# A change to a kernel

A Trainium2 kernel in raw Bass. Each change is traced through the code before it is run; then its result is given, and at the end why.

## The inputs

From the reference program:

~~~python
D_MODEL = 1024
BATCH = 1
SEQ = 256
DEPTH = 1
MEM_LEN = 256
EPS = 1e-6
S5_WIDTH = 512
S5_GROUP = 16
S5_GROUPS = S5_WIDTH // S5_GROUP
S5_STATE = 64
SGU_WIDTH = 1024
SGU_HEADS = 8
SGU_HEAD_DIM = SGU_WIDTH // SGU_HEADS
CHUNK = 128
XATTN_HEADS = 4
XATTN_HEAD_DIM = D_MODEL // XATTN_HEADS
D_FF = ((8 * D_MODEL // 3 + 255) // 256) * 256
OFF_U = S5_WIDTH
OFF_V = OFF_U + SGU_WIDTH
OFF_GA = OFF_V + SGU_WIDTH
OFF_GB = OFF_GA + D_MODEL
IN_COLS = OFF_GB + D_MODEL
DEPTH_2 = 2
GRID_W = 64
CTX_LEN = 256
HEAD_DIM = 64
BRANCH_WIDTH = D_MODEL // 2
FOURIER_GROUP_DIM = 64
FOURIER_GROUPS = BRANCH_WIDTH // FOURIER_GROUP_DIM
CONV_WIDTH = BRANCH_WIDTH
CONV_KERNEL = 31
GQA_Q_HEADS = BRANCH_WIDTH // HEAD_DIM
GQA_GROUP = 4
GQA_KV_HEADS = GQA_Q_HEADS // GQA_GROUP
DIFF_QK_DIM = HEAD_DIM
DIFF_V_DIM = 2 * HEAD_DIM
DIFF_HEADS = BRANCH_WIDTH // DIFF_V_DIM
N_BRANCH = 4
FFN_HIDDEN = -(-8 * D_MODEL // (3 * 256)) * 256
ROPE_BASE = 10000.0
Q_BLOCK = 128
LN_EPS = 1e-5
def setup_inputs(seed=0):
    out = dict(first_inputs(seed))
    for name, value in second_inputs(seed + 1).items():
        if name != "x":
            out[name + "_2"] = value
    return out
def setup_inputs(seed=0):
    import zlib
    import numpy as np
    out = dict(_drawn_inputs(seed))
    spreads = {}
    factors = {'mix_norm_g': 4.762,
     's5_lam_re': 8.0,
     's5_lam_im': 3.506,
     's5_log_step': 3.547,
     's5_b_re': 4.925,
     's5_b_im': 4.935,
     's5_c_re': 4.946,
     's5_c_im': 4.872,
     'sgu_ln_g': 8.0,
     'sgu_ln_b': 8.0,
     'sgu_bias': 7.574,
     'xattn_norm_g': 8.0,
     'mem_norm_g': 8.0,
     'ffn_norm_g': 3.892,
     'norm_mix_2': 8.0,
     'conv_b_2': 8.0,
     'conv_ln_g_2': 8.0,
     'conv_ln_b_2': 8.0,
     'q_norm_2': 8.0,
     'k_norm_2': 8.0,
     'lam_q1_2': 4.222,
     'lam_k1_2': 3.076,
     'lam_q2_2': 3.802,
     'lam_k2_2': 5.47,
     'diff_norm_2': 8.0,
     'norm_ffn_2': 6.851,
     'final_norm_2': 2.904}
    for name, (base, spread) in spreads.items():
        noise = np.random.default_rng([zlib.crc32(name.encode()), seed]).standard_normal(out[name].shape)
        drawn = base * np.exp(spread * noise) if base else spread * noise
        out[name] = __import__('jax').numpy.asarray(drawn.astype(out[name].dtype))
    for name, factor in factors.items():
        out[name] = (out[name] * factor).astype(out[name].dtype)
    return out
~~~

## The kernel

This version passes the check below. Parts that the changes do not touch are left out, as marked.

~~~python
from contextlib import ExitStack
import concourse.bass as bass
from concourse import mybir
import numpy as np
F32 = mybir.dt.float32
F32R = mybir.dt.float32r
ALU = mybir.AluOpType
ACT = mybir.ActivationFunctionType
AX = mybir.AxisListType
P = 128
T = 256
D = 1024
# ... lines 13 to 29 left out
UNIT = 2048
RAW = 4
REST = 2
# ... lines 33 to 36 left out
    at = 0
# ... lines 38 to 44 left out
NVEC = _place_columns()
FFN_BEHIND = {"c0": ("", "c0"), "x1": ("x1",)}
def schedule():
    s = [("glu", 1), ("gate_a", 4), ("proj_a", 2), ("gate_b", 4), ("proj_b", 4),
         ("out", 4), ("mem_q", 4), ("mem_o", 4)]
    def feed_forward(pre):
        return [(pre + "ffn_up", 22), (pre + "ffn_down", 11)]
    for p in ("c0", "x0", "c1", "x1"):
        if p == "c1":
            s += [(p + "kv", 1), (p + "dk", 2)] + feed_forward("x0") + [(p + "dv", 2)]
        else:
            s += [(p + k, n) for k, n in (
                ("conv_u", 2), ("conv_g", 2), ("four", 2), ("q", 2), ("kv", 1), ("dq", 2), ("dk", 2), ("dv", 2),
                ("gate0", 4), ("proj0", 2), ("gate1", 4), ("proj1", 2), ("gate3", 4), ("proj3", 2),
                ("gate2", 4), ("proj2", 2), ("out", 4))]
        for pre in FFN_BEHIND.get(p, ()):
            s += feed_forward(pre)
    return s
ROW_KIND = ("proj_a", "ffn_down")
BANKS = {"proj0": ((0, 1), (2, 3)), "gate1": ((0,), (1,), (2,), (0,)), "proj1": ((1, 2), (0, 1)),
         "gate3": ((2,), (0,), (1,), (2,)), "proj3": ((0, 1), (2, 0)), "gate2": ((1,), (2,), (0,), (1,)),
         "proj2": ((2, 3), (0, 1))}
BRANCHES = ("0", "1", "3", "2")
def row_kind(name):
    return name in ROW_KIND or name[2:] in ROW_KIND
FIRST, COUNT, BANK_USES, BANK_AFTER, UNIT_USES = {}, {}, {}, {}, {}
def _number_units():
    at, uses = 0, [0] * 4
    for name, n in schedule():
        FIRST[name], COUNT[name], BANK_USES[name] = at, n, list(uses)
        at += n
        if name[2:] in BANKS:
            for k, banks in enumerate(BANKS[name[2:]]):
                UNIT_USES[name, k] = [(b, uses[b]) for b in banks]
                uses = [x + (b in banks) for b, x in enumerate(uses)]
        elif row_kind(name):
            uses = [x + 1 for x in uses]
        elif name == "glu":
            uses = [uses[0] + 1, uses[1] + 1, uses[2], uses[3]]
        else:
            uses = [x + (n - b + 3) // 4 for b, x in enumerate(uses)]
        BANK_AFTER[name] = list(uses)
    return at
UNITS = _number_units()
def early_order():
    fill = [("zu", 0), ("zu", 1)] + [(name, k) for name in ("mem_k", "mem_v", "zv") for k in range(4)] + [("zu", 2), ("zu", 3)]
    start = [("ada", 0), ("ada", 1), ("xa", 0), ("xa", 1), ("ada", 2), ("ada", 3)]
    scan, a = [], 4
    for b, n in enumerate((4, 3, 3, 4, 3, 3, 4, 4)):
        ada = [("ada", a + i) for i in range(n)]
        scan.append((fill[2 * b:2 * b + 1] + ada[:n - 2] + (fill[2 * b + 1:2 * b + 2] if b < 7 else []), ada[n - 2:]))
        a += n
    return start, scan, fill[-1:]
EARLY_START, EARLY_SCAN, EARLY_END = early_order()
EARLY = EARLY_START + [x for parts in EARLY_SCAN for part in parts for x in part] + EARLY_END
EARLY_AT = {x: i for i, x in enumerate(EARLY)}
DENSE_AT = {x: i for i, x in enumerate([x for x in EARLY if x[0] != "ada"])}
def early_slot(i):
    return (i + 4 - len(EARLY) % 4) % 4
EARLY_LANDED = [sum(early_slot(i) == slot for i in range(len(EARLY))) for slot in range(4)]
MID = range(32, 40)
FILL_ADA = range(40, 48)
MID_BEFORE = {("gate_a", 2): (0,), ("proj_a", 1): (1,), ("gate_b", 1): (2,), ("gate_b", 3): (3,), ("proj_b", 2): (4,),
# ... lines 108 to 113 stand in the diff
    def plus(self, k):
        return Unit(self.first + k, self.turn)
    def count(self, k=0):
        return self.first + 4 * self.turn + k
    def quarter(self):
        return self.first // 4 + 1 + EARLY_LANDED[self.first % 4] + self.turn
def build(nc, t, out, consts):
    ctx = ExitStack()
    with ctx:
        def sb(name, shape, dt=F32):
            return ctx.enter_context(nc.sbuf_tensor(name, shape, dt))
        def sem(name):
            return ctx.enter_context(nc.semaphore(name))
        raw = sb("raw", [P, RAW, UNIT])
        over = ExitStack()
        with over:
            s5h = over.enter_context(nc.sbuf_tensor("s5h", [P, 8192], F32))
        w_high = sb("w_high", [P, RAW, UNIT], F32R)
        over = ExitStack()
        with over:
            s5z = over.enter_context(nc.sbuf_tensor("s5z", [P, 4096], F32))
        w_rest = sb("w_rest", [P, REST, UNIT], F32R)
        ahead_of_n = sb("ahead_of_n", [P, 48])
        over = ExitStack()
        with over:
            n_mem = over.enter_context(nc.sbuf_tensor("n_mem", [P, DC, T], F32))
            n_x = over.enter_context(nc.sbuf_tensor("n_x", [P, DC, T], F32))
        n_high = sb("n_high", [P, DC, T], F32R)
        n_rest = sb("n_rest", [P, DC, T], F32R)
        behind_n = sb("behind_n", [P, 208])
        over = ExitStack()
        with over:
            hx = over.enter_context(nc.sbuf_tensor("hx", [P, DC, T], F32))
            hc = over.enter_context(nc.sbuf_tensor("hc", [P, DC, T], F32))
# ... lines 148 to 153 stand in the diff
        kv_r = sb("kv_r", [P, 5632], F32R)
        ident = sb("ident", [P, P])
        dft64 = sb("dft64", [P, 2 * P])
        rope = sb("rope", [P, 2, T])
        over = ExitStack()
        with over:
            ada_rows = over.enter_context(nc.sbuf_tensor("ada_rows", [P, LAYERS, P], F32))
        qd_r = sb("qd_r", [P, T], F32R)
        b_ada = sb("b_ada", [P, LAYERS, 48])
        swap = sb("swap", [P, P])
        dup = sb("dup", [P, 2, P])
        pair_ones = sb("pair_ones", [P, P])
        ones = sb("ones", [P, P])
        masks = sb("masks", [P, 4])
        cols = sb("cols", [P, NVEC])
        cols2 = sb("cols2", [P, 6])
        tapc = sb("tapc", [P, LAYERS, TAPS * HC])
        mod = sb("mod", [P, LAYERS, 96])
        modg = sb("modg", [P, LAYERS, 2, 2, DC])
        silu_c = sb("silu_c", [P, DC, 2])
        flat = sb("flat", [P, 3])
        lam = sb("lam", [P, LAYERS, 8])
        stats = sb("stats", [P, 2, 8])
        soft = sb("soft", [P, 4, 4])
        q_scale = behind_n[:, 0:16].rearrange("p (a h) -> p a h", a=2)
        rstd = sb("rstd", [P, T])
        m = sb("m", [P, DC, T])
        gate = sb("gate", [P, DC, T])
        rope_sign = behind_n[:, 16:17]
        halves = [m[:, 0:HC, :], m[:, HC:DC, :]]
        over = ExitStack()
        with over:
            hid_high = over.enter_context(nc.sbuf_tensor("hid_high", [P, FC, T], F32R))
            hid_rest = over.enter_context(nc.sbuf_tensor("hid_rest", [P, FC, T], F32R))
        over = ExitStack()
        with over:
            b_high = over.enter_context(nc.sbuf_tensor("b_high", [P, HC, T], F32R))
            again = ExitStack()
            with again:
                b_sq = again.enter_context(nc.sbuf_tensor("b_sq", [P, HC, T], F32))
            b_rest = over.enter_context(nc.sbuf_tensor("b_rest", [P, HC, T], F32R))
            again = ExitStack()
            with again:
                work = again.enter_context(nc.sbuf_tensor("work", [P, 9216], F32))
            work_r = over.enter_context(nc.sbuf_tensor("work_r", [P, 9216], F32R))
        over = ExitStack()
        with over:
            b_land = over.enter_context(nc.sbuf_tensor("b_land", [P, 2048], F32))
        over = ExitStack()
        with over:
            s5w = over.enter_context(nc.sbuf_tensor("s5w", [P, 11264], F32))
        dft256 = work[:, 0:1024].rearrange("p (s l k) -> p s l k", s=2, l=2)
        conv_in = work[:, 1024:1024 + HC * (T + 2 * PAD)].rearrange("p (c t) -> p c t", c=HC)
        acc = work[:, 2176:3200].rearrange("p (c t) -> p c t", c=HC)
        qk = work[:, 3200:4480].rearrange("p (c t) -> p c t", c=HC + 1)
        dq = work[:, 4480:5504].rearrange("p (c t) -> p c t", c=HC)
        t1 = work[:, 5504:6784].rearrange("p (c t) -> p c t", c=HC + 1)
        t2 = work[:, 6784:8064].rearrange("p (c t) -> p c t", c=HC + 1)
        oT = work[:, 8064:9088].rearrange("p (c t) -> p c t", c=HC)
        og = work[:, 0:1024].rearrange("p (c t) -> p c t", c=HC)
        zu = work[:, 0:2048].rearrange("p (c t) -> p c t", c=DC)
        zv = work[:, 2048:4096].rearrange("p (a n) -> p a n", a=2)
        o_mem = work[:, 2048:4096].rearrange("p (c t) -> p c t", c=DC)
        out_high, out_rest = (work_r[:, i:i + 2048].rearrange("p (c t) -> p c t", c=DC) for i in (0, 2048))
# ... lines 218 to 250 left out
        tab_c = [s5a(0).rearrange(q4, r=4), s5a(2).rearrange(q4, r=4)]
        tab_s = [s5a(1).rearrange(q4, r=4), s5a(3).rearrange(q4, r=4)]
        yb_high, yb_rest = hid_high[:, 0:DC, :], work_r[:, 2048:4096].rearrange("p (c t) -> p c t", c=DC)
        zset = [(m[:, 0:4, :], gate[:, 0:4, :], s5a(4).rearrange(q4, r=4), s5a(5).rearrange(q4, r=4)),
                [s5z[:, 1024 * i:1024 * (i + 1)].rearrange(q4, r=4) for i in range(4)]]
        z_re, z_im = m[:, 4:8, :], gate[:, 4:8, :]
        BT = s5w[:, 0:2048].rearrange("p (i n k) -> p i n k", i=2, n=8)
        CT = s5w[:, 6144:8192].rearrange("p (i n k) -> p i n k", i=2, n=8)
        powers = s5h[:, 6144:8192].rearrange("p (i h n k) -> p i h n k", i=2, h=2, n=TILES)
        lo_c, hi_c, lo_s, hi_s = (powers[:, i, h] for i in range(2) for h in range(2))
        s5c = kv[:, 5120:5280].rearrange("p (i n) -> p i n", i=5)
        doubled = kv[:, 4096:4608].rearrange("p (i k h n) -> p i k h n", i=2, k=4, h=2)
        squared = kv[:, 4608:4672].rearrange("p (i n) -> p i n", i=2)
        xaT, xaR, yT = hc[:, 0:4, :], hc[:, 4:8, :], hc[:, 4:8, :]
        bblk = s5z[:, 0:2048].rearrange("p (i n g c) -> p i n g c", i=2, n=TILES, g=2)
        braw = s5z[:, 2048:3072].rearrange("p (i n c) -> p i n c", i=2, n=TILES)
        bbar = s5z[:, 3072:4096].rearrange("p (i n c) -> p i n c", i=2, n=TILES)
        btmp = work[:, 8192:8704].rearrange("p (n c) -> p n c", n=TILES)
        craw = work[:, 4096:5120].rearrange("p (i n k) -> p i n k", i=2, n=8)
        cblk = work[:, 6144:8192].rearrange("p (i n g k) -> p i n g k", i=2, n=8, g=2)
        rows = s5h[0:TILES, 4096:4096 + 16 * P].rearrange("p (i k) -> p i k", i=16)
        L = ctx.enter_context(nc.psum_tensor("L", [P, 4, 512], F32))
        M = ctx.enter_context(nc.psum_tensor("M", [P, 4, 512], F32))
        score_bank = (M[:, 0, :], M[:, 1, :])
        turned_bank = (M[:, 2, :], L[:, 3, :])
        head_bank = M[:, 3, :]
        landed = [sem(f"landed{i}") for i in range(RAW)]
        high_ready, rest_ready, unit_done = sem("high_ready"), sem("rest_ready"), sem("unit_done")
        early_done, early_out = sem("early_done"), sem("early_out")
        ident_in, x_in, mem_in, ctx_in, masks_in, rows_in, braw_in, craw_in = [
            sem(x) for x in ("ident_in", "x_in", "mem_in", "ctx_in", "masks_in", "rows_in", "braw_in", "craw_in")]
        params_turned, params_out, tokens_turned, blocks_turned, blocks_out, mod_turned, sgu_turned, sgu_w_out = [
            sem(x) for x in ("params_turned", "params_out", "tokens_turned", "blocks_turned", "blocks_out", "mod_turned",
                             "sgu_turned", "sgu_w_out")]
        s5_pow, n_again_high, n_again = sem("s5_pow"), sem("n_again_high"), sem("n_again")
        x_out, s5_cblk, s5_add, ln_centred = sem("x_out"), sem("s5_cblk"), sem("s5_add"), sem("ln_centred")
        mid_in = [sem(f"mid_in{i}") for i in range(2)]
        fill_in = [sem(f"fill_in{i}") for i in range(2)]
        mid_done, fill_done, late_rows_in = sem("mid_done"), sem("fill_done"), sem("late_rows_in")
        bank_free = [sem(f"bank_free{i}") for i in range(4)]
        consts_in, params_in = sem("consts_in"), sem("params_in")
        sgu_in, dft_in, lam_in = sem("sgu_in"), sem("dft_in"), sem("lam_in")
        flats_set, dve_step, act_step, pool_step = sem("flats_set"), sem("dve_step"), sem("act_step"), sem("pool_step")
        turned, turned_out = sem("turned"), sem("turned_out")
        sq_ready, sum_ready, ms_ready, root_ready, scaled, n_high_ready, n_ready = [
            sem(x) for x in ("sq_ready", "sum_ready", "ms_ready", "root_ready", "scaled", "n_high_ready", "n_ready")]
        ada_row, ada_rows_in, mod_ready = sem("ada_row"), sem("ada_rows_in"), sem("mod_ready")
        silu_ready = sem("silu_ready")
        s5_act_in, s5_act, s5_coef_rows, s5_coef, s5_blk, s5_tab = [
            sem(x) for x in ("s5_act_in", "s5_act", "s5_coef_rows", "s5_coef", "s5_blk", "s5_tab")]
        s5_bt, s5_bu, s5_rot, s5_scan, s5_w, s5_y, s5_yout, xa_ready = [
            sem(x) for x in ("s5_bt", "s5_bu", "s5_rot", "s5_scan", "s5_w", "s5_y", "s5_yout", "xa_ready")]
        gelu_y, branch_ready, glu_sig, merged = [
            sem(x) for x in ("gelu_y", "branch_ready", "glu_sig", "merged")]
        ln_sum, ln_sq, ln_root, ln_ready, sgu_mm, sgu_out, m_split = [
            sem(x) for x in ("ln_sum", "ln_sq", "ln_root", "ln_ready", "sgu_mm", "sgu_out", "m_split")]
        h_ready, q_ready, k_ready, v_ready, scores, neg_max, expd, probs, probs_T, probs_T_high, attended, o_ready = [
            sem(x) for x in ("h_ready", "q_ready", "k_ready", "v_ready", "scores", "neg_max", "expd", "probs",
                             "probs_T", "probs_T_high", "attended", "o_ready")]
        probs_T_rest, op_high, op_rest = sem("probs_T_rest"), sem("op_high"), sem("op_rest")
        up_act, hid_ready = sem("up_act"), sem("hid_ready")
        z_ready, four1, four1c, four2 = sem("z_ready"), sem("four1"), sem("four1c"), sem("four2")
        conv_a, conv_sig, conv_step, conv_st, conv_stc, conv_root, conv_n = [
            sem(x) for x in ("conv_a", "conv_sig", "conv_step", "conv_st", "conv_stc", "conv_root", "conv_n")]
# ... lines 315 to 320 stand in the diff
        on_sq, on_sum, on_ms, on_root = sem("on_sq"), sem("on_sum"), sem("on_ms"), sem("on_root")
        lam_dot, lam_exp = sem("lam_dot"), sem("lam_exp")
        stored, spilled, restored = sem("stored"), sem("spilled"), sem("restored")
        block = ctx.enter_context(nc.Block())
        def col(name, c, n=1):
            return cols[:, COLS[name] + c:COLS[name] + c + n]
        def each_unit(eng, name, body, start=0):
            first, n = FIRST[name] + start, COUNT[name] - start
            turns = 0 if name.endswith("ffn_down") else n // 4
            if turns > 1:
                with eng.Fori(0, turns) as i:
                    for k in range(4):
                        body(Unit(first + k, i), start + 4 * i + k, k)
            else:
                turns = 0
            for k in range(4 * turns, n):
                body(Unit(first + k), start + k, start + k)
        def uses(name, k, turn=0):
            return BANK_USES[name][k % 4] + k // 4 + turn
        def split_high(act, u):
            act.wait_ge(landed[u.first % 4], 16 * u.quarter())
            if u.first >= 4:
                act.wait_ge(unit_done, u.count(-3))
            else:
                act.wait_ge(s5_y, 8)
# ... lines 346 to 353 stand in the diff
            if u.first + 3 < last:
                split_high(act, u.plus(3))
        def ahead_rest(dve, u, last):
            if u.first + 1 < last:
                split_rest(dve, u.plus(1))
        PASSES = (("c0", 0, 1), ("x0", 0, 0), ("c1", 1, 1), ("x1", 1, 0))
        NORM_H = {0: 1, 1: 2, 3: 4, 5: 6, 7: 8}
        RESTORED = {4: 16, 8: 32}
        NORM_OF = {"c0": 3, "x0": 7, "c1": 8, "x1": 11}
        FFN_NORM = {"": 4, "c0": 5, "x0": 9, "x1": 12}
        BEFORE_NORM = {2: "out", 6: "ffn_down", 9: "x0out", 11: "x0ffn_down", 12: "x1out", 13: "x1ffn_down"}
        OPEN_NORMS = (2, 12)
        NORMS_BEHIND = {"mem": (3,), "c0gqa": (4, 5, 6, 7), "x0gqa": (8, 9), "x1gqa": (12,)}
        NEXT_NORM = {"": 5, "c0": 7, "x0": 10}
        LAST_ALONE = OPEN_NORMS + (11,)
        OUT_NORM = {"c0": 4, "x0": 8}
        FULL_OF = {"c0": 0, "x0": 1, "x1": 2}
        ROPE_OF = {"x0": 0, "x1": 1}
        HID_OF = {"": 0, "c0": 1, "x0": 2, "x1": 3}
        NUM_OF = {p[0]: i for i, p in enumerate(PASSES)}
        DVE_CHUNKS = HC
        CONV_STEPS = HC + DVE_CHUNKS * (TAPS - 1)
        SCALED = [DC * k for k in range(14)]
        NREADY = {k: DC * i for i, k in enumerate((2, 3, 4, 5, 7, 8, 9, 10, 11, 12))}
        NHIGH, NHIGH_EVENTS = {}, {}
        count = 0
        for x in ("yb", "merged", 2, "o_mem", 3, "c0", 4, 5, 7, "x0", 8, 9, 10, 11, "x1", 12):
            if isinstance(x, int):
                NHIGH[x] = count
                count += DC
            else:
                NHIGH_EVENTS[x] = count
                count += 4
        y1 = work[:, 5504:7552].rearrange("p (c a k) -> p c a k", c=HC, a=2)
        def after(name, b):
            return BANK_AFTER[name][b]
        def evacuated(eng, name):
            for b in range(4):
                eng.wait_ge(bank_free[b], after(name, b))
        def multiplied(eng, name):
            eng.wait_ge(unit_done, FIRST[name] + COUNT[name])
        FILL = {"mem": (), "diff": (("gate1", 0, 4), ("proj1", 0, 1)),
                "gqa": (("proj1", 1, 2), ("gate3", 0, 4), ("proj3", 0, 2), ("gate2", 0, 2))}
        AHEAD = {"mem": 0, "diff": 0, "gqa": 4}
        def fill_units(key):
            return [(key[:2] + name, k) for name, k0, k1 in FILL[kind_of(key)] for k in range(k0, k1)]
        def quarters_at(key, i):
            units, ahead, n = fill_units(key), AHEAD[kind_of(key)], len(TASKS[key])
            spread = 4 * len(units) - ahead
            at = range(ahead) if i < 0 else range(ahead + spread * i // n, ahead + spread * (i + 1) // n)
            return [units[x // 4] + (x % 4,) for x in at]
        def ended_at(key, i):
            return [(name, k) for name, k, q in quarters_at(key, i) if q == 3]
        TASKS = {}
        def _tasks():
            g = group = head = 0
            for key, heads, maps in [("mem", MEM_HEADS, 1)] + [(p + k, h, n) for p in ("c0", "x0", "x1")
                                                              for k, h, n in (("diff", DIFF_HEADS, 2), ("gqa", 8, 1))]:
                tasks = []
                for h in range(heads):
                    for qt in range(2):
                        for mp in range(maps):
                            tasks.append(dict(g=g, group=group, head=head, h=h, qt=qt, map=mp,
                                              whole=mp == maps - 1, end=mp == maps - 1 and qt == 1))
# ... lines 418 to 487 left out
                    eng.dma_start(ada_rows[at:at + 4, l, :], flat_rope[32 * q + s:32 * q + s + 1, :]).then_inc(landed_, 16)
        def s5_tile(b):
            return 4 * (b % 4) + (16 if b < 4 else 0)
        @block.sync
        def _(sp):
            sp.dma_start(ident[:, :], consts["ident"]).then_inc(ident_in, 16)
            sp.dma_start(x_rows, t["x"][0].rearrange("(a p) n -> p a n", p=P)).then_inc(x_in, 16)
            sp.dma_start(masks[:, :], consts["masks"]).then_inc(masks_in, 16)
            sp.dma_start(par[0:2, P:2 * P], t["diff_norm_2"]).then_inc(params_in, 16)
            for k, name in enumerate(("q_norm_2", "k_norm_2")):
                for h in range(2):
                    sp.dma_start(par[2 + 2 * k:4 + 2 * k, P + h * HEAD:P + (h + 1) * HEAD], t[name]).then_inc(params_in, 16)
            for l in range(LAYERS):
                sp.dma_start(par[0:TAPS * HC, (2 + l) * P:(3 + l) * P],
                             t["conv_w_2"][l].rearrange("k (c n) -> (k c) n", n=P)).then_inc(params_in, 16)
                sp.dma_start(par[0:48, 1024 + l * P:1024 + (l + 1) * P],
                             t["b_ada_2"][l].rearrange("(r k) -> r k", k=P)).then_inc(params_in, 16)
            sp.dma_start(gate[:, :, :].rearrange("p a t -> p (a t)").rearrange("p (a n) -> p a n", a=2),
                         t["mem"][0].rearrange("(a p) n -> p a n", p=P)).then_inc(mem_in, 16)
            w_in = t["w_in"][0]
            early_from = {"xa": (w_in, 0), "zu": (w_in, HALF), "zv": (w_in, HALF + D),
                          "mem_k": (t["w_k"][0], 0), "mem_v": (t["w_v"][0], 0)}
            def load_early(i):
                name, k = EARLY[i]
                slot = early_slot(i)
                if i >= 4:
                    sp.wait_ge(early_done, i - 3)
                if name == "ada":
                    l, g, kc = k // 24, k // 8 % 3, k % 8
                    sp.dma_start(raw[:, slot, :], t["w_ada_2"][l, kc * P:(kc + 1) * P, g * UNIT:(g + 1) * UNIT]).then_inc(landed[slot], 16)
                else:
                    w, at = early_from[name]
                    sp.dma_start(raw[:, slot, :].rearrange("p (k n) -> p k n", k=DC),
                                 w.rearrange("(k p) n -> p k n", p=P)[:, :, at + 256 * k:at + 256 * (k + 1)]).then_inc(landed[slot], 16)
            for i in range(4):
                load_early(i)
            for k, name in enumerate(("lam_q1_2", "lam_k1_2", "lam_q2_2", "lam_k2_2")):
                for l in range(LAYERS):
                    sp.dma_start(par[:, 512 + (4 * l + k) * HEAD:512 + (4 * l + k + 1) * HEAD],
                                 t[name][l:l + 1, :].partition_broadcast(P)).then_inc(lam_in, 16)
            for name, dst in (("dft64", dft64), ("swap", swap), ("pair_ones", pair_ones)):
                sp.dma_start(dst[:, :], consts[name]).then_inc(consts_in, 16)
            for i in range(4, len(EARLY)):
                load_early(i)
            def ada_rows_of(a):
                return t["w_ada_2"][a // 24, a % 8 * P:(a % 8 + 1) * P, a // 8 % 3 * UNIT:(a // 8 % 3 + 1) * UNIT]
            def load_mid(i):
                if i == 0:
                    sp.wait_ge(s5_y, 8)
                elif i == 1:
                    sp.wait_ge(sgu_mm, 4)
                else:
                    sp.wait_ge(mid_done, i - 1)
                sp.dma_start(mid_slot[i % 2], ada_rows_of(MID[i])).then_inc(mid_in[i % 2], 16)
            def load_fill(i):
                if i < 2:
                    sp.wait_ge(merged, 8)
                else:
                    sp.wait_ge(fill_done, i - 1)
                sp.dma_start(fill_slot[i % 2], ada_rows_of(FILL_ADA[i])).then_inc(fill_in[i % 2], 16)
            def load(u, src, dst=None):
                slot = u.first % 4
                if u.first >= 4:
                    sp.wait_ge(rest_ready, u.count(-3))
# ... lines 552 to 557 stand in the diff
                    for i in FILL_BEHIND_LOAD.get(u.first, ()):
                        load_fill(i)
            def load_cols(name, w, at, step=256):
                wv = w.rearrange("(k p) n -> p k n", p=P)
                k = wv.shape[1]
                each_unit(sp, name, lambda u, j, _: load(
                    u, wv[:, :, bass.ds(at + step * j, step)],
                    raw[:, u.first % 4, :].rearrange("p (k n) -> p k n", k=k)))
            def load_rows(name, w):
                wv = w.rearrange("(k p) n -> p k n", p=P)
                each_unit(sp, name, lambda u, j, _: load(
                    u, wv[:, bass.ds(2 * j, 2), :], raw[:, u.first % 4, :].rearrange("p (k n) -> p k n", k=2)), start=0)
            def load_ffn(name, gate_w, up_w, down_w):
                gv, uv = (w.rearrange("(k p) n -> p k n", p=P) for w in (gate_w, up_w))
                def one(u, j, k):
                    half = (j - (k % 2)) * 128 if isinstance(j, int) else (u.turn * 512 + (k // 2) * 256)
                    load(u, (gv if k % 2 == 0 else uv)[:, :, bass.ds(half, 256)],
                         raw[:, u.first % 4, :].rearrange("p (k n) -> p k n", k=DC))
                each_unit(sp, name + "up", one)
                load_rows(name + "down", down_w)
            load(Unit(FIRST["glu"]), t["s5_w_glu"][0].rearrange("(k p) n -> p k n", p=P),
                 raw[:, FIRST["glu"] % 4, :].rearrange("p (k n) -> p k n", k=HC))
            load_cols("gate_a", w_in, HALF + 2 * D)
            load_rows("proj_a", t["w_proj_a"][0])
            load_cols("gate_b", w_in, HALF + 3 * D)
            load_cols("proj_b", t["w_proj_b"][0], 0)
            load_cols("out", t["w_out"][0], 0)
            load_cols("mem_q", t["w_q"][0], 0)
            load_cols("mem_o", t["w_xo"][0], 0)
            def load_ffns(*behind):
                for pre in behind:
                    l = 1 if pre == "x1" else 0
                    load_ffn(pre + "ffn_", *((t["w_gate"][0], t["w_up"][0], t["w_down"][0]) if pre == "" else
                                             (t["w_ffn1_2"][l], t["w_ffn3_2"][l], t["w_ffn2_2"][l])))
            for p, l in (("c0", 0), ("x0", 0), ("c1", 1), ("x1", 1)):
                w = t["w_in_2"][l]
                if p != "c1":
                    load_cols(p + "conv_u", w, 512)
                    load_cols(p + "conv_g", w, 1024)
                    load_cols(p + "four", w, 0)
                    load_cols(p + "q", w, 1536)
                load_cols(p + "kv", w, 2048)
                if p != "c1":
                    load_cols(p + "dq", w, 2304)
                load_cols(p + "dk", w, 2816)
                if p == "c1":
                    load_ffns("x0")
                load_cols(p + "dv", w, 3328)
                if p == "c1":
                    continue
                other = (hx if p == "c0" else hc)[:, :, :].rearrange("p a t -> p (a t)")
                if p != "x1":
                    sp.wait_ge(h_ready, 5 if p == "c0" else 9)
                    sp.dma_start(spill, other).then_inc(spilled, 16)
                for b in BRANCHES:
                    load_cols(p + f"gate{b}", w, 3840 + int(b) * D)
                    load_cols(p + f"proj{b}", t[("w_four_2", "w_conv_2", "w_gqa_2", "w_diff_2")[int(b)]][l], 0, 512)
                load_cols(p + "out", t["w_out_2"][l], 0)
                if p != "x1":
                    sp.wait_ge(o_ready, NHEADS[p + "gqa"])
                    sp.wait_ge(spilled, 16 * (FULL_OF[p] + 1))
                    sp.dma_start(other, spill).then_inc(restored, 16)
                load_ffns(*FFN_BEHIND.get(p, ()))
        @block.gpsimd
        def _(pool):
# ... lines 623 to 651 left out
            def make_table(b):
# ... lines 653 to 670 left out
                pool.sem_inc(s5_tab, 1)
# ... lines 672 to 727 left out
        def _(pe):
            mm = nc.tensor.matmul
            def begin(u, banks):
                pe.wait_ge(rest_ready, u.count(1))
# ... lines 732 to 734 left out
            def parts(u, shape):
                return [w[:, u.first % n, :].rearrange("p (k n) -> p k n", k=shape)
                        for w, n in ((w_high, RAW), (w_rest, REST))]
# ... lines 738 to 743 left out
            def first_unit(u, k, name, chunk, xh, xr):
# ... lines 745 to 751 left out
                ins.then_inc(unit_done, 1)
# ... lines 753 to 756 left out
            def cols_unit(u, k, name, xh, xr, kc=DC):
# ... lines 758 to 763 left out
                ins.then_inc(unit_done, 1)
            def quarter_unit(name, k, q):
                u = Unit(FIRST[name] + k)
# ... lines 767 to 776 left out
                else:
                    wh, wr = parts(u, DC)
                    o, c0 = q // 2, q % 2 * 4
                    for c in range(c0, c0 + 4):
                        ins = product(L[:, banks[0], o * T:(o + 1) * T], wh[:, c, o * P:(o + 1) * P], wr[:, c, o * P:(o + 1) * P],
                                      n_high[:, c, :], n_rest[:, c, :], c == 0, c == DC - 1)
                if q == 3:
                    ins.then_inc(unit_done, 1)
# ... lines 785 to 790 left out
            def cols_linear(name, before={}, chunk=None, start=0, xh=n_high, xr=n_rest):
                def one(u, j, k):
                    if isinstance(j, int) and j in before:
                        before[j]()
                    if chunk is not None and u.first == FIRST[name]:
# ... lines 796 to 799 left out
            def rows_linear(name, before={}):
                def one(u, j, k):
# ... lines 802 to 810 left out
                    ins.then_inc(unit_done, 1)
                each_unit(pe, name, one)
            def acc_unit(u, xh, xr, at, first, last, halfway=None):
                wh, wr = parts(u, 2)
                for c in range(2):
                    for o in range(DC):
                        if halfway is not None and c == 0 and o == DC // 2:
# ... lines 818 to 822 left out
                ins.then_inc(unit_done, 1)
            def acc_linear(name, xh, xr, before={}):
                first, n = FIRST[name], COUNT[name]
# ... lines 826 to 870 left out
            def attention(key, before, parts_of, values_of, beside={}, clear={}, between=None, ahead=None):
# ... lines 872 to 919 left out
                if ahead is not None:
# ... lines 921 to 926 left out
                for i, x in enumerate(tasks):
# ... lines 928 to 933 left out
                    if between is not None:
# ... lines 935 to 953 left out
            def early_cols(x, acts, chunk=None):
                w, bank = early_begin(x)
                if chunk is None:
# ... lines 957 to 1098 left out
            u = Unit(FIRST[name])
# ... lines 1100 to 1105 left out
            ins.then_inc(unit_done, 1)
# ... lines 1107 to 1155 left out
            def feed_forward(pre):
# ... lines 1157 to 1162 left out
                if pre == "c0":
# ... lines 1164 to 1167 left out
            for num, (p, l, s) in enumerate(PASSES):
# ... lines 1169 to 1172 left out
                def fourier_heads():
                    evacuated(pe, p + "four")
                    pe.wait_ge(root_ready, NORM_OF[p] + 1)
                    if p == "c0":
# ... lines 1177 to 1213 left out
                if full:
                    cols_linear(p + "conv_u", chunk=first_chunk)
                    if p == "c0":
# ... lines 1217 to 1227 left out
                else:
                    cols_linear(p + "kv", chunk=first_chunk)
                    cols_linear(p + "dk", before={0: lambda: (turn_v(), square_sums()), 1: lambda: norm(9)})
                    feed_forward("x0")
# ... lines 1232 to 1279 left out
        def _(act):
            A = nc.scalar.activation
            def linear(name, one, beside={}, start=0, until={}):
                def step(u, j, k):
# ... lines 1284 to 1286 left out
                    if one is not None:
                        act.wait_ge(unit_done, u.count(1))
                        ins = one(j, k, u)
                        if ins is not None:
# ... lines 1291 to 1317 left out
            def highs_of(k, shift, c0=0, c1=DC):
                if k not in (2, 4):
                    act.wait_ge(mod_ready, 2 if k in (8, 10, 11, 12) else 1)
                for c in range(c0, c1):
# ... lines 1322 to 1334 left out
            def gate_out(name, k):
                nf, at = FULL_OF[name[:2]], BRANCHES.index(name[-1])
                act.wait_ge(merged, 8 + 16 * nf + (4 * (at - 1) + k + 1 if at else 0))
                act.wait_ge(unit_done, FIRST[name] + k + 1)
# ... lines 1339 to 1341 left out
            def unit_ended(name, k, more=True):
                if name[2:6] == "gate":
                    gate_out(name, k)
                if more:
                    ahead_high(act, Unit(FIRST[name] + k + 1), UNITS)
            def attention(key, beside={}, ahead=None):
# ... lines 1348 to 1350 left out
                def split(at, only=None):
                    for what, h, x, _ in SPLITS[key, at]:
                        if only is not None and h != only:
# ... lines 1354 to 1376 left out
                if ahead is None:
# ... lines 1378 to 1381 left out
                if kind_of(key) == "diff":
                    ahead_high(act, Unit(FIRST[fill_units(key)[0][0]]), UNITS)
# ... lines 1384 to 1442 left out
            def ada_out(grp, src):
# ... lines 1444 to 1451 left out
                act.sem_inc(ada_row, 1)
# ... lines 1453 to 1565 left out
            def feed_forward(pre):
# ... lines 1567 to 1581 left out
                first, n = FIRST[pre + "ffn_up"], COUNT[pre + "ffn_up"]
                def step(u, j, k2):
                    ahead_high(act, u, UNITS)
                    if k2 % 2 == 0:
                        act.wait_ge(unit_done, u.count(1))
# ... lines 1587 to 1589 left out
                with act.Fori(0, n // 4 - 1) as i:
                    for k2 in range(4):
                        ahead_high(act, Unit(first + 4 + k2, i), UNITS)
                        if k2 % 2 == 0:
                            act.wait_ge(unit_done, Unit(first + 4 + k2, i).count(1))
# ... lines 1595 to 1600 left out
                if k is None:
                    linear(pre + "ffn_down", None)
                else:
                    beside = {4: lambda: squares_of(k, hx if pre == "c0" else hc), 6: lambda: root_of(k),
                              7: lambda: highs_of(k, shift_of[k], 0, 4), 8: lambda: highs_of(k, shift_of[k], 4, DC)}
                    if pre == "c0":
                        beside[0], beside[2] = lambda: squares_of(6, hx), lambda: root_of(6)
                    linear(pre + "ffn_down", None, beside)
                    if pre == "x0":
                        squares_of(11, hx)
            for num, (p, l, s) in enumerate(PASSES):
# ... lines 1612 to 1621 left out
                if p == "c0":
                    act.wait_ge(late_rows_in, 16 * 8 * 3)
                    act.dma_start(rope[:, :, :], consts["rope"].rearrange("p (a t) -> p a t", a=2)).then_inc(consts_in, 16)
                if full:
                    if p == "c0":
# ... lines 1627 to 1670 left out
                if not full:
                    feed_forward("x0")
# ... lines 1673 to 1710 left out
                if rx is not None:
# ... lines 1712 to 1726 left out
                if p in OUT_NORM:
                    def squares_behind_merge(k):
                        act.wait_ge(m_split, 4 * (3 + nf) + 4)
                        squares_of(k, hx if p == "c0" else hc)
# ... lines 1731 to 1745 left out
        def _(dve):
# ... lines 1747 to 1752 left out
            def linear(name, one=None, beside={}, start=0, until={}):
                def step(u, j, k):
# ... lines 1755 to 1757 left out
                    if one is not None:
                        dve.wait_ge(unit_done, u.count(1))
# ... lines 1760 to 1766 left out
            def scale_chunk(h, gain, c, dst=None, root=None):
                V.scalar_tensor_tensor((m if dst is None else dst)[:, c, :], h[:, c, :], gain(c), rstd[:, :] if root is None else root,
                                       ALU.mult, ALU.mult).then_inc(scaled, 1)
            def scale_chunks(h, gain, c0=0, c1=DC, dst=None, root=None):
                for c in range(c0, c1):
# ... lines 1772 to 1776 left out
            def rest_chunks(k, shift, c0=0, c1=DC):
                for c in range(c0, c1):
# ... lines 1779 to 1791 left out
            def turn_out(h, base):
# ... lines 1793 to 1798 left out
                dve.sem_inc(h_ready, 1)
            def n_split(src, count, scale=None, b0=0, b1=4, to_high=n_high, to_rest=n_rest):
                for b in range(b0, b1):
                    dve.wait_ge(n_high_ready, count + b + 1)
                    rest, x, high = to_rest[:, 2 * b:2 * b + 2, :], src[:, 2 * b:2 * b + 2, :], to_high[:, 2 * b:2 * b + 2, :].bitcast(F32)
                    if scale is None:
# ... lines 1805 to 1807 left out
            def merge_unit(name, k):
                i = name[-1]
                at, owner = BRANCHES.index(i), name[:2] + "gate" + i
                dve.wait_ge(unit_done, FIRST[name] + k + 1)
                for x, (bank, used) in enumerate(UNIT_USES[name, k]):
# ... lines 1813 to 1823 left out
                    else:
                        dve.sem_inc(merged, 1)
            def unit_ended(name, k, more=True):
                if name[2:6] == "proj":
                    merge_unit(name, k)
                if more:
                    ahead_rest(dve, Unit(FIRST[name] + k + 1), UNITS)
            def add_to_h(name, h, gain, beside={}, until={}):
# ... lines 1832 to 1838 left out
                dve.sem_inc(h_ready, 1)
            def merge_rows(name, first, beside={}):
                linear(name, beside=beside)
                dve.wait_ge(unit_done, FIRST[name] + COUNT[name])
                def pair(x, b):
                    return x[:, 2 * b:2 * b + 2, :].rearrange("p a t -> p (a t)")
                for b in range(5):
                    if b < 4:
                        V.tensor_tensor(pair(m if first else gate, b), pair(gate, b), L[:, b, :], ALU.mult).then_inc(bank_free[b], 1)
                    if b:
                        dve.wait_ge(bank_free[b - 1], after(name, b - 1))
                        if first:
                            dve.sem_inc(merged, 1)
                        else:
                            V.tensor_tensor(pair(m, b - 1), pair(m, b - 1), pair(gate, b - 1), ALU.add).then_inc(merged, 1)
            def attention(key, out_of, negl=None, beside={}, ahead=None):
# ... lines 1855 to 1866 left out
                def normalise(i, x):
# ... lines 1868 to 1871 left out
                    if negl is None:
# ... lines 1873 to 1887 left out
                if ahead is None:
# ... lines 1889 to 1892 left out
                for i, x in enumerate(tasks):
# ... lines 1894 to 1905 left out
                    if i == 0 and kind_of(key) == "diff":
                        ahead_rest(dve, Unit(FIRST[fill_units(key)[0][0]]), UNITS)
# ... lines 1908 to 2014 left out
            dve.sem_inc(s5_pow, 1)
# ... lines 2016 to 2107 left out
            def modulation_out(l, bank):
# ... lines 2109 to 2115 left out
                dve.sem_inc(mod_ready, 1)
            dve.sem_inc(h_ready, 1)
            dve.sem_inc(h_ready, 1)
# ... lines 2119 to 2134 left out
            def turned_context(b):
                dve.wait_ge(turned, b + 1)
                V.tensor_copy(hc[:, 2 * b:2 * b + 2, :].rearrange("p a t -> p (a t)"), L[:, b % 2, :]).then_inc(ctx_out, 1)
                if b == 3:
                    dve.wait_ge(ctx_out, 4)
                    dve.sem_inc(h_ready, 1)
# ... lines 2141 to 2164 left out
            def feed_forward(pre):
                h = hc if pre == "c0" else hx
# ... lines 2167 to 2173 left out
                first, cnt = FIRST[pre + "ffn_up"], COUNT[pre + "ffn_up"]
                base = FC // 2 * HID_OF[pre]
                steps = n[0]
                def pair(i, k2, gates, done):
# ... lines 2178 to 2187 left out
                    dve.sem_inc(bank_free[k2 - 1], 1)
                    dve.sem_inc(bank_free[k2], 1)
# ... lines 2190 to 2192 left out
                def turn(i):
                    for k2 in range(4):
                        u = Unit(first + k2, i)
                        ahead_rest(dve, u, UNITS)
                        if k2 % 2:
                            if pre == "x0":
                                dve.wait_ge(kd_in, 64 * 3)
                            dve.wait_ge(unit_done, u.count(1))
# ... lines 2201 to 2205 left out
                for k2 in range(cnt - 4 * turns):
                    u = Unit(first + 4 * turns + k2)
                    ahead_rest(dve, u, UNITS)
                    if k2 % 2:
                        dve.wait_ge(unit_done, u.count(1))
# ... lines 2211 to 2214 left out
                if next_ is None:
                    linear(name)
                else:
                    if pre == "":
                        g_, s_, src = ffn_gain("c0"), ffn_shift("c0"), hc
                    else:
                        p_, src = ("x0", hx) if pre == "c0" else ("c1", hc)
                        g_, s_ = mix_gain(*PASSES[NUM_OF[p_]][1:]), mix_shift(*PASSES[NUM_OF[p_]][1:])
                    def last_chunks():
                        scale_chunks(hx, last_gain, 3, DC, hx)
                        dve.wait_ge(scaled, SCALED[6] + DC)
                        dve.sem_inc(h_ready, 1)
# ... lines 2227 to 2229 left out
                    if pre == "c0":
# ... lines 2231 to 2233 left out
                dve.wait_ge(unit_done, FIRST[name] + COUNT[name])
# ... lines 2235 to 2240 left out
                dve.sem_inc(h_ready, 1)
            for num, (p, l, s) in enumerate(PASSES):
# ... lines 2243 to 2260 left out
                if not full:
                    linear(p + "kv")
                    linear(p + "dk", beside={1: lambda: (inverse_root(9), scale_chunks(hx, ffn_gain("x0")))},
                           until={0: lambda: (v_out(), mean_squares(), k_normed())})
                    rest_chunks(9, ffn_shift("x0"))
                    feed_forward("x0")
# ... lines 2267 to 2277 left out
                def taps_done():
                    dve.wait_ge(conv_step, CONV_STEPS * (nf + 1))
                    dve.sem_inc(conv_st, 1)
# ... lines 2281 to 2303 left out
                def conv_centre():
# ... lines 2305 to 2307 left out
                    dve.sem_inc(conv_n, 1)
# ... lines 2309 to 2311 left out
                def conv_scale():
# ... lines 2313 to 2316 left out
                    dve.sem_inc(conv_n, 1)
# ... lines 2318 to 2322 left out
                linear(p + "conv_u", beside={1: lambda: modulation_out(1, 1)} if p == "c0" else {})
# ... lines 2324 to 2334 left out
                linear(p + "dq", beside={0: lambda: (taps(12, 4), q_scales(), rotate_q() if rx is not None else signed_sines()), 1: lambda: taps(16, 2)})
# ... lines 2336 to 2340 left out
                if rx is not None:
# ... lines 2342 to 2358 left out
                def heads_normed():
                    head_normed(2)
                    dve.sem_inc(q_ready, 1)
# ... lines 2362 to 2380 left out
                if p in OUT_NORM:
                    k = OUT_NORM[p]
                    src, g_, s_ = (hx, ffn_gain(""), zero) if p == "c0" else (hc, mix_gain(1, 1), mix_shift(1, 1))
# ... lines 2384 to 2426 left out
def kernel(**inputs):
# ... lines 2428 to 2431 left out
    for name in _INS:
        a = np.ascontiguousarray(inputs[name])
        arrays[f"in_{name}"] = a
        t[name] = nc.dram_tensor(f"in_{name}", a.shape, mybir.dt.from_np(a.dtype), kind="ExternalInput").ap()
    for name, a in shape_constants().items():
        arrays[f"const_{name}"] = a
        consts[name] = nc.dram_tensor(f"const_{name}", a.shape, mybir.dt.from_np(a.dtype), kind="ExternalInput").ap()
    out = nc.dram_tensor("out_0", (1, T, D), F32, kind="ExternalOutput").ap()
# ... lines 2440 to 2442 left out
~~~

## The check

Each version is built for the chip and then run in the instruction-level simulator with its race detector on. The run must end, and the outputs must be finite and agree with the reference within bounds. A version can fail by a data race, a semaphore race, a deadlock, NaN or inf, wrong values, a read of memory that it has not written, or a refusal by the build. The simulator fills memory that was never written with NaN and refuses most reads of bytes that still belong to an earlier tile. The race detector takes semaphore waits and drains, with what follows from them, as order. Queue order serves between TensorE's matmuls and transposes, except in the row-tile case below; on another engine it does not order a compute instruction's write after an earlier compute instruction's read, whatever the distance. It also counts as data races, when nothing orders them, two engines on one PSUM bank and 32-partition quadrant, reads included; two matmuls from different row tiles of one tiling mode into one bank and quadrant; and two Pool instructions in which different Q7 cores both read or both write the same 16 partitions, the cores being counted from each operand's start partition. A wait on an engine's compute instruction covers its earlier compute instructions. Most reads of SBUF or PSUM bytes last written under another tensor's name are refused, padding included.

## Change 1, to the kernel above

~~~diff
--- before.py
+++ after.py
@@ -108,6 +108,10 @@
               ("out", 1): (5,), ("norm", 2): (6, 7)}
 MID_BEHIND_LOAD = {3: (0,), 6: (1,), 8: (2,), 11: (3,), 13: (4,), 15: (5,), 18: (6,), 21: (7,)}
 FILL_BEHIND_LOAD = {20: (0, 1), 26: (2, 3, 4, 5, 6, 7)}
+KEPT = 15
+def kept_at(p, unit):
+    at = unit - FIRST[p + "gate1"] - 1
+    return at if 0 <= at < KEPT else None
 class Unit:
     def __init__(self, first, turn=0):
         self.first, self.turn = first, turn
@@ -148,6 +152,7 @@
         hx_r = sb("hx_r", [P, DC, T], F32R)
         hc_r = sb("hc_r", [P, DC, T], F32R)
         spill = nc.dram_tensor("spill", (P, DC * T), F32).ap()
+        kept_rest = [nc.dram_tensor(f"kept_rest{i}", (P, UNIT), F32R).ap() for i in range(KEPT)]
         over = ExitStack()
         with over:
             kv = over.enter_context(nc.sbuf_tensor("kv", [P, 5632], F32))
@@ -315,6 +320,7 @@
         qk_sq, qk_sum, qk_ms, qk_root, qk_n, d_rot, kd_in = [
             sem(x) for x in ("qk_sq", "qk_sum", "qk_ms", "qk_root", "qk_n", "d_rot",
                              "kd_in")]
+        rest_out, rest_in = sem("rest_out"), [sem(f"rest_in{i}") for i in range(REST)]
         qn_sum, qn_root = sem("qn_sum"), sem("qn_root")
         sq_added, ctx_out = sem("sq_added"), sem("ctx_out")
         half_in = [sem(f"half_in_{x}") for x in ("q", "dq", "dk", "k")]
@@ -346,8 +352,16 @@
             nc.scalar.activation(w_high[:, u.first % 4, :], raw[:, u.first % 4, :], ACT.Copy).then_inc(high_ready, 1)
         def split_rest(dve, u):
             dve.wait_ge(high_ready, u.count(1))
+            at = kept_at("x0", u.first)
+            if at is not None:
+                dve.wait_ge(rest_in[u.first % REST], 16 * (at // REST + 1))
+                dve.sem_inc(rest_ready, 1)
+                return
             if u.first >= 2:
                 dve.wait_ge(unit_done, u.count(-1))
+            out_at = kept_at("c0", u.first - REST)
+            if out_at is not None:
+                dve.wait_ge(rest_out, 16 * (out_at + 1))
             nc.vector.tensor_tensor(w_rest[:, u.first % 2, :], raw[:, u.first % 4, :],
                                     w_high[:, u.first % 4, :].bitcast(F32), ALU.subtract).then_inc(rest_ready, 1)
         def ahead_high(act, u, last):
@@ -552,6 +566,14 @@
                 else:
                     sp.wait_ge(early_done, len(EARLY) - 3 + u.first)
                 sp.dma_start(raw[:, slot, :] if dst is None else dst, src).then_inc(landed[slot], 16)
+                stored_ = kept_at("c0", u.first - 4)
+                if stored_ is not None:
+                    sp.dma_start(kept_rest[stored_], w_rest[:, u.first % REST, :]).then_inc(rest_out, 16)
+                again = kept_at("x0", u.first - 3)
+                if again is not None:
+                    sp.wait_ge(rest_out, 16 * KEPT)
+                    sp.wait_ge(unit_done, u.count(-4))
+                    sp.dma_start(w_rest[:, (u.first - 3) % REST, :], kept_rest[again]).then_inc(rest_in[(u.first - 3) % REST], 16)
                 if isinstance(u.turn, int) and u.turn == 0:
                     for i in MID_BEHIND_LOAD.get(u.first, ()):
                         load_mid(i)
~~~

### Trace

1. The diff, hunk by hunk.
 - `KEPT = 15` and `kept_at(p, unit)` map unit numbers to 0..14, starting one past `FIRST[p + "gate1"]`.
 - `kept_rest`: fifteen DRAM tensors (P, 2048), F32R.
 - Semaphores: one `rest_out`, and two `rest_in`, chosen by `REST` slot.
 - `split_rest`: for a kept x0 unit the subtraction becomes a wait on `rest_in` and a bare `sem_inc(rest_ready, 1)`. Two units after a kept c0 unit it waits `rest_out >= 16*(out_at+1)` before writing `w_rest`.
 - `load`: adds a store of `w_rest` to DRAM for unit u-4 in c0, and a DMA back into `w_rest` for unit u-3 in x0.

2. Unit numbers. Before c0 come 1+4+2+4+4+4+4+4 = 27 units. The c0 inputs take 15, so gate0 is 42, proj0 is 46 and gate1 is 48. Kept c0 units are 49..63: gate1 1..3, proj1, gate3, proj3, gate2 (3+2+4+2+4 = 15). c0proj2 is 64, out is 66..69, and two feed-forwards of 33 bring x0 to 136. x0gate1 is then 157 and the kept x0 units are 158..172. Both passes use layer 0, and the weights and column offsets do not depend on the pass. Value `at` therefore names the same weight block in both, and reusing the rest is right.

3. Could a `Fori` unit confuse `kept_at`? Touched load units are 53..67 and 161..175. All lie in linears of at most 4 units, where `turns > 1` is false, so `first` is the true unit. Feed-forward begins at 70, 103, 182 and 260, outside every window.

4. Slots. Store at=0 is issued in load(53), reading slot 53 % 2 = 1, which is 49 % 2. Restore at=0 is issued in load(161) into slot 158 % 2 = 0, where PE reads unit 158. Its `rest_in[0]` wait is 16*(0//2+1) = 16. at=1 uses `rest_in[1]` at 16, and at=2 uses `rest_in[0]` at 32. The last, at=14 (unit 172), is the eighth on slot 0, with wait 128. All match.

5. Is the restore ordered against earlier use of its slot? Load(161) waits `unit_done >= 157`, so unit 156, the previous tenant of slot 0, is finished. For 160, load(163) waits `unit_done >= 159`, so unit 158 is finished, and by then DVE has passed the `rest_in[0] >= 16` wait. Each `rest_in` semaphore thus has one transfer in flight. Closed by `sp.wait_ge(unit_done, u.count(-4))`.

6. Can `dve.sem_inc(rest_ready, 1)` overtake the subtraction of unit 157? Its wait on `rest_in[0]` needs the DMA issued in load(161), which is behind `wait_ge(rest_ready, 158)`, the completion of that very subtraction. Between kept units the increments follow in sequence. PE sees the DMA's bytes through `rest_in` and then `rest_ready`. Raw slot reuse is also safe: the ACT read ended before `high_ready`, on which DVE still waits. DVE's next real write, unit 173, needs `unit_done` over 171; unit 174 needs 172.

7. Deadlock in x0? SP in load(161) waits for unit 156. That unit has its load, high split and rest already within reach of issued loads. Formerly load(162) needed the rest of 158, which itself needed unit 156 done, so the dependency is no tighter. The last restore, in load(175), precedes SP's `o_ready` wait. In c0, the split of 65 needs store 14, issued in load(67), and load(67) needs only the rest of 63. That also precedes the `o_ready` wait. No cycle.

8. Is DRAM read after it is written? `sp.wait_ge(rest_out, 16 * KEPT)` waits for the full 240, the sum of all fifteen stores. It can be met only when every one has landed.

9. Do the intermediate waits on `rest_out` name one store? In c0, with numbers:
 - Store 0 (unit 49, slot 1) is issued after load(53).
 - Store 1 (unit 50, slot 0) is issued after load(54), behind `rest_ready >= 51`, the split of unit 50. That split checks `kept_at("c0", 48)`, which is None, so it does not wait for `rest_out`.
 - The split of unit 51 waits `rest_out >= 16`, then overwrites slot 1, from which store 0 reads.
 
 Nothing in SP waits for store 0 before store 1 is issued. Both can be in flight while DVE stands at `rest_out >= 16`.

10. Middle trip, at=6 (unit 55, slot 1). Store 7 (unit 56) is issued in load(60) after the split of 56, which waited only for `rest_out >= 96`, stores 0..5. The split of 57 waits for 112. With 96 counted, the remaining 16 may come from store 6, from store 7, or partly from each. Last trip: the split of 64 (out_at 13 - 1 = 12 by unit 62) needs correcting: 64 - 2 = 62, so out_at is 13 and the wait is 224, while store 14 is issued in load(67) after `rest_ready >= 64`, the split of 63. Again two stores can share the count.

11. Does the common SP queue close this? The Trainium skill's DMA page says completion is not FIFO per issuing engine. It also says that two in-flight DMAs sharing one semaphore can let a wait pass early, and advises one semaphore per in-flight slot. `unit_done` orders PE's reads of slot 1 but not the DMA's read. So the wait can be met by the wrong increment, and behind it the DVE write of `w_rest` is unordered with store 0's read. `rest_in` is split by slot; `rest_out` is not.

12. Operands and space. DMA between F32R SBUF and F32R DRAM has no cast, so the SP queue is legal. No SBUF is added. The three semaphores are few.

13. Weighing. Addresses, values, restore order and progress hold. The fault is the shared `rest_out`: the wait for 16 can be met by store 0 or store 1, first at the split of unit 51. The overwrite race on `w_rest` is its consequence and ranks behind it. The forecast is a semaphore race report, with a remaining chance that the detector takes the two stores of one queue as ordered.

Verdict before the run: it fails with a semaphore race (chance of passing: 22 in 100).

### Result

The version was refused by the build.

~~~text
ValueError: only gpsimd can initiate dmas that cast (dtypes that differ, or float32r to float32r), but attempted to cast in_=AP(tensor=SBTensorHandle(name='w_rest', shape=VecI64([128, 2, 2048]), dtype=dt.float32r, base_partition=0, manual_sbuf_range=None, manual_base_name=None, donated_from=None), offset=2048, ap=[[4096, 128], [1, 2048]], const_val=None, runtime_checks=(), dep_tracking_offset=None) to out=AP(tensor=DRamTensorHandle(name='kept_rest0', shape=VecI64([128, 2048]), dtype=dt.float32r, base_partition=0, manual_sbuf_range=None, manual_base_name=None, donated_from=None), offset=0, ap=[[2048, 128], [1, 2048]], const_val=None, runtime_checks=(), dep_tracking_offset=None)
  line 585, in load_cols: each_unit(sp, name, lambda u, j, _: load(
  line 343, in each_unit: body(Unit(first + k), start + k, start + k)
  line 585, in <lambda>: each_unit(sp, name, lambda u, j, _: load(
  line 571, in load: sp.dma_start(kept_rest[stored_], w_rest[:, u.first % REST, :]).then_inc(rest_out, 16)
~~~

## Trying a fix

The message refuses the store at line 571: `sp.dma_start` moves `w_rest` (offset 2048, so slot 1) to `kept_rest0`, both float32r. The build counts float32r to float32r as a cast, which only gpsimd may start, so step 12 is wrong. The change set this off by declaring `kept_rest` as F32R and moving the F32R `w_rest` to it with `sp.dma_start`. The restore in `load` has the same slip. A repair must move the bits as F32 on both sides; the subtraction has already made the values float32r, and a view keeps the transfers in SP's order. Step 9's fault lies behind it: store 1's increment on `rest_out` is ordered neither after store 0's nor after the wait for 16. One semaphore per slot cures that, since the next store there follows the split that waited.

~~~diff
--- before.py
+++ after.py
@@ -153,5 +153,5 @@
         hc_r = sb("hc_r", [P, DC, T], F32R)
         spill = nc.dram_tensor("spill", (P, DC * T), F32).ap()
-        kept_rest = [nc.dram_tensor(f"kept_rest{i}", (P, UNIT), F32R).ap() for i in range(KEPT)]
+        kept_rest = [nc.dram_tensor(f"kept_rest{i}", (P, UNIT), F32).ap() for i in range(KEPT)]
         over = ExitStack()
         with over:
@@ -321,5 +321,5 @@
             sem(x) for x in ("qk_sq", "qk_sum", "qk_ms", "qk_root", "qk_n", "d_rot",
                              "kd_in")]
-        rest_out, rest_in = sem("rest_out"), [sem(f"rest_in{i}") for i in range(REST)]
+        rest_out, rest_in = [[sem(f"{x}{i}") for i in range(REST)] for x in ("rest_out", "rest_in")]
         qn_sum, qn_root = sem("qn_sum"), sem("qn_root")
         sq_added, ctx_out = sem("sq_added"), sem("ctx_out")
@@ -362,5 +362,5 @@
             out_at = kept_at("c0", u.first - REST)
             if out_at is not None:
-                dve.wait_ge(rest_out, 16 * (out_at + 1))
+                dve.wait_ge(rest_out[u.first % REST], 16 * (out_at // REST + 1))
             nc.vector.tensor_tensor(w_rest[:, u.first % 2, :], raw[:, u.first % 4, :],
                                     w_high[:, u.first % 4, :].bitcast(F32), ALU.subtract).then_inc(rest_ready, 1)
@@ -569,10 +569,11 @@
                 stored_ = kept_at("c0", u.first - 4)
                 if stored_ is not None:
-                    sp.dma_start(kept_rest[stored_], w_rest[:, u.first % REST, :]).then_inc(rest_out, 16)
+                    sp.dma_start(kept_rest[stored_], w_rest[:, u.first % REST, :].bitcast(F32)).then_inc(rest_out[u.first % REST], 16)
                 again = kept_at("x0", u.first - 3)
                 if again is not None:
-                    sp.wait_ge(rest_out, 16 * KEPT)
+                    for i in range(REST):
+                        sp.wait_ge(rest_out[i], 16 * ((KEPT + i) // REST))
                     sp.wait_ge(unit_done, u.count(-4))
-                    sp.dma_start(w_rest[:, (u.first - 3) % REST, :], kept_rest[again]).then_inc(rest_in[(u.first - 3) % REST], 16)
+                    sp.dma_start(w_rest[:, (u.first - 3) % REST, :].bitcast(F32), kept_rest[again]).then_inc(rest_in[(u.first - 3) % REST], 16)
                 if isinstance(u.turn, int) and u.turn == 0:
                     for i in MID_BEHIND_LOAD.get(u.first, ()):
~~~

With F32 on both sides neither transfer casts. Slot 1 takes eight stores and slot 0 seven, so the final waits are 128 and 112, and each slot has one store in flight. One more semaphore is used. The main risk is that the build demands a float32r producer for the bytes that the matmuls read, which the F32 restore is not; a lesser one lies in left-out lines. A pass is somewhat likelier than not. Chance of passing: 62 in 100.

The patched version passed the check.

The run confirms the cure of the refusal: the F32 views build, and the forecast's feared demand for a float32r producer did not come. The store, the restore and the SP queue all stay; one semaphore is added. That a repair must move the bits as F32 on both sides was too strict: the message leaves a DMA that casts to gpsimd; that form was not run. No run tested the split of `rest_out` alone, so that hunk rests on reading, and the patched version was not run on a chip. No further printed place shows the same slip.

## Why change 1 failed

The rule is the cast row of the Trainium skill's page "DMA: Bandwidth & Descriptors": a float32r source is read as float32, so a float32r destination always casts, and a cast belongs to GpSimd. Before the change, the printed SP transfers stayed clear of it: `spill`, `hx`, `hc` and `raw` are all `F32`. The patch cures the fault.

On a chip. The build refuses this version, so no program exists and nothing reaches a chip.

The trace in hindsight. Step 12 went wrong: "DMA between F32R SBUF and F32R DRAM has no cast, so the SP queue is legal." It took equal dtypes to mean no cast. The `F32R` of the added declaration, that of `w_rest` and the `sp.dma_start` were all printed, and step 1 had listed the dtype.

Steps 9 to 11 found a second fault by reading. No run shows it, because the build stopped first. The patched version does not have it.

Step 13 forecast a semaphore race and weighed no refusal by the build, which comes before any run.

To carry over. When a change adds a DMA that touches a float32r tensor, check the dtypes of both sides against the issuing queue before any ordering question. A float32r destination counts as a cast even from a float32r source, and only GpSimd may start a DMA that casts.
